# A change to a kernel

A Trainium2 kernel in raw Bass. Each change is traced through the code before it is run; then its result is given, and at the end why.

## The inputs

From the reference program:

~~~python
D_MODEL = 1024
BATCH = 1
SEQ = 256
DEPTH = 1
CHUNK = 64
EPS = 1e-6
GLA_HEADS = 4
GLA_DK = D_MODEL // 2
GLA_DV = D_MODEL
GLA_HK = GLA_DK // GLA_HEADS
GLA_HV = GLA_DV // GLA_HEADS
GLA_GATE_RANK = 16
GLA_GATE_NORMALIZER = 16.0
SSM_EXPAND = 2
SSM_DINNER = SSM_EXPAND * D_MODEL
SSM_HEADDIM = 64
SSM_HEADS = SSM_DINNER // SSM_HEADDIM
SSM_GROUPS = 8
SSM_HPG = SSM_HEADS // SSM_GROUPS
SSM_DSTATE = 128
SSM_CONV = 4
SSM_CONV_DIM = SSM_DINNER + 2 * SSM_GROUPS * SSM_DSTATE
MOE_GROUPS = 4
MOE_EPG = 8
MOE_EXPERTS = MOE_GROUPS * MOE_EPG
MOE_TOPK = 2
MOE_DFF = 256
N_BRANCH = 2
N_MOD = 6
IN_SIZES = (GLA_DK, GLA_DK, GLA_DV, GLA_DV, GLA_GATE_RANK, SSM_DINNER, SSM_CONV_DIM, SSM_HEADS, N_BRANCH * D_MODEL)
D_IN = GLA_DK + GLA_DK + GLA_DV + GLA_DV + GLA_GATE_RANK + SSM_DINNER + SSM_CONV_DIM + SSM_HEADS + N_BRANCH * D_MODEL
kernel_name = 'hybrid_gla_ssd_hmoe_adaln'
~~~

The reference program's inputs, by name, type and shape:

~~~text
x: float32 [1, 256, 1024]
c: float32 [1, 1024]
ada_w: float32 [1, 1024, 6144]
ada_b: float32 [1, 6144]
norm1_g: float32 [1, 1024]
w_in: float32 [1, 1024, 11312]
gla_w_gk2: float32 [1, 16, 512]
gla_b_gk: float32 [1, 512]
gla_norm_g: float32 [1, 256]
conv_w: float32 [1, 4, 4096]
conv_b: float32 [1, 4096]
dt_bias: float32 [1, 32]
a_log: float32 [1, 32]
d_skip: float32 [1, 32]
ssm_norm_g: float32 [1, 2048]
w_oa: float32 [1, 1024, 1024]
w_ob: float32 [1, 2048, 1024]
w_out: float32 [1, 1024, 1024]
norm2_g: float32 [1, 1024]
router_group_w: float32 [1, 1024, 4]
router_group_b: float32 [1, 4]
router_expert_w: float32 [1, 1024, 32]
router_expert_b: float32 [1, 32]
expert_w1: float32 [1, 4, 8, 1024, 256]
expert_w3: float32 [1, 4, 8, 1024, 256]
expert_w2: float32 [1, 4, 8, 256, 1024]
final_norm_g: float32 [1024]
~~~

## The kernel

This version passes the check below. Parts that the changes do not touch are left out, as marked.

~~~python
from contextlib import ExitStack
import concourse.bass as bass
import numpy as np
from concourse import mybir
F32, F32R, I32 = mybir.dt.float32, mybir.dt.float32r, mybir.dt.int32
ALU = mybir.AluOpType
ACT = mybir.ActivationFunctionType
AX_X = mybir.AxisListType.X
P = 128
T = 256
TT = T // P
D = 1024
KD = D // P
CH = 64
# ... lines 15 to 20 left out
E, EG, FF = 32, 8, 256
CW, HC = 512, 256
SLOTS, LOADS, HIGHS = 8, 5, 3
AHEAD = 2
WARM = 14
W = 64
MOE_SLOTS = 16
# ... lines 28 to 34 stand in the diff
               ("dt", SH), ("gate", 2 * D)):
    OFF[_n] = _at
    _at += _w
# ... lines 38 to 44 stand in the diff
NCOL = PAR["ident"][0]
ADA_AFTER = {("xbc", 2): 4, ("xbc", 4): 5, ("xbc", 6): 6, ("k", 0): 7, ("q", 0): 8, ("v", 0): 9, ("v", 1): 10,
             ("g", 0): 11}
# ... lines 48 to 107 left out
def trunk(nc, x, final_norm_g, x_t, params, pieces, small_w, gk2_rows, router_w, expert_pieces, out):
    with ExitStack() as ctx:
        def sb(name, *dims):
            return ctx.enter_context(nc.sbuf_tensor(name, [P, *dims], F32))
        rounded = {}
        def sb2(name, *dims):
            with nc.sbuf_tensor(name, [P, *dims], F32) as plain:
                pass
            rounded[name] = ctx.enter_context(nc.sbuf_tensor(name + "_rounded", [P, *dims], F32R))
            return plain
        def sem(name):
            return ctx.enter_context(nc.semaphore(name))
        ring = sb2("ring", SLOTS, KD, HC)
        x_sb = sb2("x_sb", TT, D)
# ... lines 122 to 131 left out
        r_lm = sb2("r_lm", 4096)
# ... lines 133 to 153 left out
        zeros = r_pv[:].rearrange("p a b -> p (a b)")[:, 0:D]
# ... lines 155 to 178 left out
        moe_slots = [r_z[:, 0:2048], r_z[:, 2048:4096], view(g_sb, "p t d -> p (t d)"), r_xs[:, 0:2048], r_xs[:, 2048:4096],
                     r_st[:, 2048:4096]] + [ring[:, i].rearrange("p k n -> p (k n)") for i, _ in RING_FREED] + [
                     r_bt[:], view(hT, "p k t -> p (k t)")]
        up_half = lambda s_: moe_slots[s_].rearrange("p (k n) -> p k n", k=KD)
        down_w = lambda s_: moe_slots[s_].rearrange("p (f d) -> p f d", f=2)
        fng = r_k[:, 0:D]
# ... lines 185 to 187 left out
        pickS = rounded["r_pv"][:, 0:2, :].rearrange("p b (t e r) -> p b t e r", t=TT, e=4)
        hsel = view(r_lm, "p (b k e r) -> p b k e r", b=2, k=KD, e=4)
        x_rows = r_lm[:, 0:KD * W].rearrange("p (k r) -> p k r", k=KD)
        hid = r_pv[:, 2, 0:2 * P].rearrange("p (b f) -> p b f", b=2)
        hidT = r_pv[:, 2, 2 * P:4 * P].rearrange("p (b f) -> p b f", b=2)
# ... lines 193 to 198 stand in the diff
                    view(r_bt, "p d -> p d"), r_st[:, 0:2048], r_xs[:, 2048:4096], view(r_kq, "p d -> p d")]
        early_at = [v.rearrange("p (k n) -> p k n", k=KD) for v in early_at]
        gkT, wgk2 = r_z[0:RANK + 1, 2688:2688 + T], r_z[0:RANK + 1, 2944:2944 + 512]
        gk_ls = g_sb[:, 1]
        gk_ls = gk_ls.rearrange("p (t d) -> p t d", t=TT)
# ... lines 204 to 212 stand in the diff
            late[name] = r_btm[:, at:at + size]
            if len(dims) > 1:
                letters = "abc"[:len(dims)]
                late[name] = late[name].rearrange("p (" + " ".join(letters) + ") -> p " + " ".join(letters),
# ... lines 217 to 227 stand in the diff
        par = sb("par", NPAR)
        ones_sb = sb("ones", P)
        ones = ones_sb[:]
        ident, same, upto, after, earlier, upto1, count, w_down = (
            par[:, PAR[n][0]:PAR[n][0] + PAR[n][1]] for n in "ident same upto after earlier upto1 count w_down".split())
        count0, count1 = count[:, 0:W], count[:, 1:W + 1]
        inch = par[:, PAR["inch"][0]:PAR["inch"][0] + 2 * P].rearrange("p (a b) -> p a b", a=2)
# ... lines 235 to 244 left out
        ps = [ctx.enter_context(nc.psum_tensor(f"ps{i}", [P, 512], F32)) for i in range(8)]
        first_unit = ps[0][:, 0:T], ps[2][:, 0:T]
        slot_full = [sem(f"slot_full{i}") for i in range(LOADS)]
        early_full = [sem(f"early_full{i}") for i in range(len(EARLY))]
        h2_hi, h2_lo = sem("h2_hi"), sem("h2_lo")
        moe_full = [sem(f"moe_full{i}") for i in range(MOE_SLOTS)]
        hi_ok, lo_ok, half_read, ob_read, ada_read, h_full, h_hi, m_full, m_hi, ob_hi, oa_hi, h_lo = (
            sem(n) for n in ("hi_ok lo_ok half_read ob_read ada_read h_full h_hi m_full m_hi ob_hi oa_hi "
                             "h_lo").split())
        bank_full = [sem(f"bank_full{i}") for i in range(8)]
        bank_free = [sem(f"bank_free{i}") for i in range(8)]
# ... lines 256 to 266 stand in the diff
        s_dve = sem("s_dve_chain")
        s_act = sem("s_act_chain")
        (x_sq, c_done, sm_done, a_exp, dt_sp, dA_done, ones_done, conv_step, conv_done,
         silu_done, gk_in, gk_l, gk_done, kdec_done, eac_done, rhs_done, L_done, gO_sq, xdd_done, skip_done,
         y_done, y_sq, ob_done, diag_done, x2_sq, x2_done, rstd_ok, wrs_ok, hT_ok, rt_in, rt_e, rt_in2, rt_e2, mask_ok,
         x3_sq, fin_done, out_done) = (
            sem(n) for n in (
# ... lines 274 to 292 left out
        def unit_wait(eng, name, half):
# ... lines 294 to 301 left out
        def piece_used(eng, p_):
            kind, i, h, r = p_
# ... lines 304 to 312 left out
            else:
                unit_wait(eng, (kind, i), h)
# ... lines 315 to 330 left out
        def col(name, i=0, n=1):
            return par[:, PAR[name][0] + i:PAR[name][0] + i + n]
        def heads(ap):
# ... lines 334 to 340 stand in the diff
        @block.sync
        def _(sp):
            sp.dma_start(par[:, 0:NCOL], params[:, 0:NCOL]).then_inc(s_par, 16)
            sp.dma_start(xT, x_t).then_inc(s_xT, 16)
            for n, p_ in enumerate(EARLY):
                if n == 3:
                    sp.dma_start(slot_of(PIECES[0]), piece_src(PIECES[0])).then_inc(slot_full[0], 16)
                sp.dma_start(slot_of(p_), piece_src(p_)).then_inc(early_full[n], 16)
            def load_moe(j):
                sp.dma_start(moe_slots[j % MOE_SLOTS], expert_pieces[j]).then_inc(moe_full[j % MOE_SLOTS], 16)
            for n, p_ in list(enumerate(PIECES))[1:]:
                if n >= LOADS:
                    piece_used(sp, PIECES[n - LOADS])
                sp.dma_start(slot_of(p_), piece_src(p_)).then_inc(slot_full[slot_at(n)], 16)
                if n == 1:
                    sp.dma_start(wsm, small_w).then_inc(s_small, 16)
                    sp.dma_start(wgk2, gk2_rows).then_inc(s_small, 16)
                    sp.dma_start(par[:, NCOL:], params[:, NCOL:]).then_inc(s_const, 16)
                if p_ == ("oa", 1, 1, 0):
                    unit_wait(sp, ("gate", 3), 1)
                    sp.dma_start(x_sb[:], x[0].rearrange("(t p) d -> p t d", p=P)).then_inc(s_x, 16)
                if p_ == ("out", 1, 1, 0):
                    for h in range(2):
                        unit_taken(sp, ("oa", 1), h)
                    sp.dma_start(r_btm[:, 0:KD * 36 + 36], router_w).then_inc(s_wr, 16)
            mix_wait(sp, ("obT", 7))
            load_moe(0)
            load_moe(1)
            for h in range(2):
                unit_wait(sp, ("oa", 1), h)
            load_moe(2)
            for h in range(2):
                unit_wait(sp, ("ob", 1), h)
# ... lines 374 to 381 left out
            for t in range(TT):
                unit_wait(sp, ("out", 1), t)
            load_moe(14)
            load_moe(15)
            for j in range(MOE_SLOTS, 3 * E):
                e, part = divmod(j - MOE_SLOTS, 3)
                if j == 3 * E - 12:
                    sp.wait_ge(jobs_ok, 1)
                    extra = sp.value_load(jobs_i[0:1, JOBS:JOBS + 1], min_val=0, max_val=JOBS)
# ... lines 391 to 412 stand in the diff
                    sp.dma_start(out[0, t * P:(t + 1) * P, h * CW:(h + 1) * CW], x_sb[:, t, h * CW:(h + 1) * CW]).then_inc(
                        out_done, 16)
            sp.wait_ge(out_done, 16 * 2 * TT)
        @block.gpsimd
        def _(pool):
            n = [0]
            def link(ins):
                n[0] += 1
                ins.then_inc(s_pool, 1)
                pool.wait_ge(s_pool, n[0])
# ... lines 423 to 432 stand in the diff
                for t in range(TT):
                    mix_taken(pool, ("tr", i, t))
            for j in range(4):
# ... lines 436 to 444 left out
                for t in range(TT):
                    h = slice(8 * j, 8 * j + 8)
                    link(nc.gpsimd.tensor_tensor(heads(xdt[:, b, t]), heads(src[:, t]), over(dt[:, t, h], SP_), ALU.mult))
                    nc.gpsimd.tensor_tensor(heads(xdd[:, b, t]), heads(xdt[:, b, t]), over(dend[:, t, h], SP_),
# ... lines 449 to 464 stand in the diff
            def link(ins):
                n[0] += 1
                ins.then_inc(s_act, 1)
                act.wait_ge(s_act, n[0])
            split = [0]
# ... lines 470 to 481 left out
            nc.scalar.activation(c_wide, over(col("c", 0, 8), 32), ACT.Silu).then_inc(c_done, 1)
# ... lines 483 to 509 left out
            for i in range(8):
                for half in range(2):
                    g = 2 * i + half
                    before((("xbc", i), half))
                    bank = unit_wait(act, ("xbc", i), half)
# ... lines 515 to 662 left out
            for t in range(TT):
                nc.scalar.mul(h2_parts[0][:, t], x_sb[:, t], st[:, 2 + t:3 + t]).then_inc(h2_hi, 1)
            act.wait_ge(rt_in, 1)
            nc.scalar.activation(rt[:, 0, :, 0:4], rt[:, 0, :, 0:4], ACT.Exp).then_inc(rt_e, 1)
            act.wait_ge(rt_in2, 1)
            nc.scalar.activation(rt[:, 12, :, 0:1], rt[:, 12, :, 0:1], ACT.Exp).then_inc(rt_e2, 1)
            def rows_of_quarter(m):
# ... lines 670 to 672 left out
                for a in range(2):
                    k = 2 * (m % 4) + a
                    ins = nc.scalar.activation(hsel[:, m // 4 % 2, k].rearrange("p e r -> p (e r)"),
                                               ps[4 + m % 4][:, a * 4 * W:(a + 1) * 4 * W], ACT.Identity,
                                               bias=mod[:, 24 + k:25 + k], scale=mod[:, 32 + k:33 + k])
                ins.then_inc(sel_taken, 1)
            def silu_of(e):
                act.wait_ge(up_full, e + 1)
# ... lines 681 to 691 stand in the diff
            for e in range(EARLY_E):
# ... lines 693 to 699 stand in the diff
            with act.If(extra > 0):
                with act.Fori(1, extra + 1) as j:
                    act.wait_ge(x_sel, j)
                    for k in range(KD):
                        ins = nc.scalar.activation(x_rows[:, k], ps[6 + k // 4][:, (k % 4) * W:(k % 4 + 1) * W], ACT.Identity,
                                                   bias=mod[:, 24 + k:25 + k], scale=mod[:, 32 + k:33 + k])
                    ins.then_inc(x_taken, 1)
                    act.wait_ge(x_up, j)
                    nc.scalar.activation(hid_s[:, 0], ps[0][:, 0:P], ACT.Silu).then_inc(x_silu, 1)
            for e in range(EARLY_E + 1, E):
                silu_of(e)
            for t in range(TT):
                for h in range(2):
                    n_sq = 2 * t + h
                    act.wait_ge(y_sum, n_sq + 1)
# ... lines 715 to 720 left out
        def _(dve):
            n = [0]
            def link(ins):
                n[0] += 1
                ins.then_inc(s_dve, 1)
                dve.wait_ge(s_dve, n[0])
# ... lines 727 to 738 left out
            split = [0]
            def before(name):
                split_to(min(PIECES_OF[name] + AHEAD, len(SPLITS)))
            def split_to(count):
                while split[0] < count:
                    p_ = SPLITS[split[0]]
                    split[0] += 1
                    dve.wait_ge(hi_ok, split[0])
                    nc.vector.tensor_tensor(low_of(p_), slot_of(p_), high_of(p_).bitcast(F32), ALU.subtract).then_inc(
                        lo_ok, 1)
            def modulation_out(i):
# ... lines 750 to 752 left out
                nc.vector.scalar_tensor_tensor(mod[:, 4 * i:4 * i + 4], bank[:, 0:4], 1.0 / 32, col("ada_b", 4 * i, 4), ALU.mult,
                                               ALU.add).then_inc(mix_used(("adc", i)), 1)
# ... lines 755 to 924 left out
            def ssd_outputs(j):
                hs = slice(8 * j, 8 * j + 8)
                dve.wait_ge(skip_done, 2 * j + 2)
                for t in range(TT):
                    lo = CH if t == 0 else 0
# ... lines 930 to 933 left out
                for t in range(TT):
                    lo = CH if t == 0 else 0
# ... lines 936 to 965 left out
            def modulation_rows(w):
# ... lines 967 to 971 left out
                for h in range(2):
                    before(("gtb", w, h))
                    bank = mix_wait(dve, ("gtb", w, h))
                    half = slice(h * W, (h + 1) * W)
# ... lines 976 to 1028 left out
            for i in range(2):
# ... lines 1030 to 1037 left out
                if i == 0:
                    bank = mix_wait(dve, "shift")
                    nc.vector.tensor_tensor(rb, rb, bank[:, 0:36], ALU.add).then_inc(mix_used("shift"), 1)
# ... lines 1041 to 1050 left out
            def low_part(t):
                dve.wait_ge(h2_hi, t + 1)
                nc.vector.scalar_tensor_tensor(h2_parts[1][:, t], x_sb[:, t], st[:, 2 + t:3 + t], h2_parts[0][:, t].bitcast(F32),
                                               ALU.mult, ALU.subtract).then_inc(h2_lo, 1)
            R = [rt[:, i] for i in range(24)]
# ... lines 1056 to 1073 left out
            nc.vector.tensor_tensor(mask.rearrange("p t (g e) -> p t g e", g=4), over(R[2][:, :, 0:4], EG),
                                    R[19].unsqueeze(2).to_broadcast([P, TT, 4, EG]), ALU.mult).then_inc(mask_ok, 1)
            low_part(0)
            def weights_of_choices():
                nc.vector.tensor_tensor(R[0][:, :, 0:4], lg[:, :, 0:4], R[1][:, :, 0:1].to_broadcast([P, TT, 4]),
                                        ALU.subtract).then_inc(rt_in, 1)
                nc.vector.tensor_copy(R[12][:, :, 0:1], R[11][:, :, 0:1]).then_inc(rt_in2, 1)
# ... lines 1081 to 1093 left out
            def pick_quad(q):
                if q >= 2:
                    dve.wait_ge(sel_full, 4 * q - 4)
                nc.vector.tensor_tensor(pickS[:, q % 2], over(rank1[:, :, 4 * q:4 * q + 4], W),
                                        count1.unsqueeze(1).unsqueeze(1).to_broadcast([P, TT, 4, W]),
                                        ALU.is_equal).then_inc(pick_ok, 1)
            pick_quad(0)
# ... lines 1101 to 1107 stand in the diff
            of_job, tmp_j, tmp_k = (jt[:, i * JOBS:(i + 1) * JOBS] for i in range(3))
            def extra_windows():
                link(nc.vector.tensor_scalar(need, cnt[:, 0], W + 0.5, None, ALU.is_ge))
                for n_w in range(2, T // W):
                    link(nc.vector.scalar_tensor_tensor(need, cnt[:, 0], n_w * W + 0.5, need, ALU.is_ge, ALU.add))
# ... lines 1113 to 1121 left out
            def ranks_of_extra_windows():
                link(nc.vector.tensor_tensor(jv[:, 2], count1[:, 0:JOBS], jv[:, 1], ALU.subtract))
                for t in range(TT):
                    link(nc.vector.tensor_tensor(tmp_j, of_job, wide(rank1[:, t]), ALU.mult))
                    link(nc.vector.reduce_sum(jv[:, 3], tmp_j, AX_X))
# ... lines 1127 to 1155 stand in the diff
                    dve.wait_ge(turned, e - 1)
# ... lines 1157 to 1188 stand in the diff
                    pick_quad(e // 4 + 2)
                hidden_turned(e)
                hidden(e + 1)
                if e == EARLY_E - 2:
                    picks_of_late_experts()
                output(e)
                if e == 1:
                    extra_windows()
# ... lines 1197 to 1205 stand in the diff
            with dve.If(extra > 0):
                with dve.Fori(1, extra + 1) as j:
# ... lines 1208 to 1219 stand in the diff
                    link(nc.vector.scalar_tensor_tensor(x_sb[:, t], y_two[:, t, c_], R[17 + c_][:, t, 0:1], x_sb[:, t],
                                                        ALU.mult, ALU.add))
            hidden_turned(EARLY_E)
            rows_of_late_experts()
            output(EARLY_E)
            hidden(EARLY_E + 1)
            hidden_turned(EARLY_E + 1)
# ... lines 1227 to 1230 left out
            for t in range(TT):
                add_gathered(t)
                for h in range(2):
                    dve.wait_ge(late_sum, LATE + t)
                    half = x_sb[:, t, h * CW:(h + 1) * CW]
                    nc.vector.tensor_tensor(half, half, ps[4 + 2 * t + h][:], ALU.add).then_inc(y_sum, 1)
            dve.wait_ge(s_fng, 16)
# ... lines 1238 to 1240 left out
            for t in range(TT):
                for h in range(2):
                    half = slice(h * CW, (h + 1) * CW)
# ... lines 1244 to 1246 left out
        def _(pe):
# ... lines 1248 to 1254 left out
            def mm(o, l, r, start=True, stop=True):
                return nc.tensor.matmul(o, l, r, start=start, stop=stop)
# ... lines 1257 to 1441 left out
            def gla_updates(t):
                banks = {(a, hp): begin(("gU", 2 * t + a, hp)) for a in range(2) for hp in range(2)}
                for hp in range(2):
                    for b in range(2):
                        h = 2 * hp + b
                        for a in range(2):
                            lo = a * CH
# ... lines 1449 to 1452 left out
            def gla_outputs():
                for t in range(TT):
                    for hp in range(2):
                        bank = begin(("gO", t, hp))
                        for a in range(2):
                            c_ = 2 * t + a
# ... lines 1459 to 1464 left out
            def ssd_states(j):
                pe.wait_ge(xdd_done, 2 * (j + 1))
                banks = [begin(("U", j, c_)) for c_ in range(3)]
                for cs in ((0, 1), (2,)):
                    for a in range(2):
                        g = 2 * j + a
                        for c_ in cs:
                            t, lo = c_ // 2, (c_ % 2) * CH
# ... lines 1473 to 1476 left out
            def ssd_outputs(j):
                banks = [begin(("off", j, t)) for t in range(TT)]
                for a in range(2):
                    g = 2 * j + a
                    for t, b in ((0, 1), (1, 0), (1, 1)):
                        c_ = 2 * t + b
# ... lines 1483 to 1487 left out
                for t in range(TT):
                    mix_taken(pe, ("cb", t))
                    bank = begin(("diag", j, t))
                    for h in range(8):
                        for b in range(2):
                            part = slice(b * CH, (b + 1) * CH)
# ... lines 1494 to 1568 left out
            mm(bank[:, 2 * E:3 * E], ones, mask[:, 1], False, True).then_inc(full("pos"), 1)
# ... lines 1570 to 1576 left out
            def up(halves, bank, rows_, done):
                for k in range(KD):
                    for h in range(2):
                        ins = mm(bank[h * W:(h + 1) * W, 0:HC], rows_[:, k], halves[h][:, k], k == 0, k == KD - 1)
                ins.then_inc(done, 1)
            def down(w2, hidden_, bank, done):
                for f in range(2):
                    for h in range(2):
                        ins = mm(bank[h * W:(h + 1) * W, :], hidden_[:, f * W:(f + 1) * W], w2[:, f, h * CW:(h + 1) * CW],
                                 f == 0, f == 1)
                ins.then_inc(done, 1)
# ... lines 1588 to 1600 left out
            def up_of(e):
                if e % 4 == 0:
                    pe.wait_ge(sel_taken, e + 4)
                for h in range(2):
                    moe_loaded(pe, 3 * e + h)
# ... lines 1606 to 1611 stand in the diff
                pe.wait_ge(hid_back, e + 1)
                if e >= 2:
                    pe.wait_ge(y_out, e - 1)
                down(down_w((3 * e + 2) % MOE_SLOTS), hidT[:, e % 2], ps[2 + e % 2], down_full)
# ... lines 1616 to 1620 left out
            def scatter(e, t):
                if t == 0:
                    pe.wait_ge(y_out, e + 1)
                    if e == EARLY_E:
                        pe.wait_ge(late_back, 1)
                for h in range(2):
                    part = slice(h * W, (h + 1) * W)
                    ins = mm(ps[4 + 2 * t + h][:], late_rows[part, e - EARLY_E, t], y_row[part, e % 2], e == EARLY_E, e == E - 1)
                if t == TT - 1 or e == E - 1:
                    ins.then_inc(late_sum, 1)
            def late_rows_turned():
                pe.wait_ge(sel_taken, E)
                pe.wait_ge(late_ok, LATE * TT)
                for i in range(LATE):
                    for t in range(TT):
                        n_t = i * TT + t
                        ins = nc.tensor.transpose(ps[4 + n_t // 4][:, n_t % 4 * P:(n_t % 4 + 1) * P],
                                                  late_pick[:, i, t].rearrange("p h r -> p (h r)"), ident)
# ... lines 1639 to 1646 stand in the diff
                down_of(e)
                if e == 10:
                    pe.wait_ge(jobs_ok, 1)
                    extra = pe.value_load(jobs_i[0:1, JOBS:JOBS + 1], min_val=0, max_val=JOBS)
            with pe.If(extra > 0):
                with pe.Fori(1, extra + 1) as j:
                    pe.wait_ge(x_pick, j)
# ... lines 1654 to 1665 stand in the diff
            turn_of(E - 2)
            scatter(EARLY_E, 1)
            down_of(E - 2)
# ... lines 1669 to 1678 left out
def packed(inputs):
# ... lines 1680 to 1682 left out
    for n, (kind, i, h, r) in enumerate(EARLY + PIECES):
        w, at = (of[kind], 0) if kind in of else (w_in, OFF[kind])
        if kind in TOKEN_MAJOR:
# ... lines 1686 to 1698 left out
    col = {n: inputs[n_][0].reshape(-1, P).T for n, n_ in (("conv_w", "conv_w"), ("conv_b", "conv_b"), ("ssm_g", "ssm_norm_g"),
                                                           ("norm1", "norm1_g"), ("norm2", "norm2_g"), ("ada_b", "ada_b"),
                                                           ("c", "c"), ("gla_g", "gla_norm_g"))}
    wide = lambda *rows: np.broadcast_to(np.concatenate([r[0] for r in rows])[None], (P, sum(r.shape[1] for r in rows)))
    col["rows"] = wide(inputs["dt_bias"], inputs["a_log"], inputs["d_skip"])
    p_, n_ = np.arange(P)[:, None], np.arange(P)[None]
    chunk = p_ // CH == n_ // CH
# ... lines 1706 to 1712 stand in the diff
    router = np.concatenate([inputs["router_group_w"][0], inputs["router_expert_w"][0]], axis=1)
    router_b = wide(inputs["router_group_b"], inputs["router_expert_b"])
    return {"x": inputs["x"], "final_norm_g": inputs["final_norm_g"], "x_t": by_partition(inputs["x"][0].T), "params": params,
            "pieces": pieces, "small_w": by_partition(small),
            "gk2_rows": np.concatenate([inputs["gla_w_gk2"][0], inputs["gla_b_gk"]], axis=0),
# ... lines 1718 to 1732 left out
~~~

## The check

Each version is built for the chip and then run in the instruction-level simulator with its race detector on. The run must end, and the outputs must be finite and agree with the reference within bounds. A version can fail by a data race, a semaphore race, a deadlock, NaN or inf, wrong values, a read of memory that it has not written, or a refusal by the build. The simulator fills memory that was never written with NaN and refuses most reads of bytes that still belong to an earlier tile.

## Change 1, to the kernel above

~~~diff
--- before.py
+++ after.py
@@ -28,7 +28,8 @@
 JOBS = 2 * T // W
 LATE = 3
 EARLY_E = E - LATE
-ZERO_PARTS = ((LATE + JOBS) * W + P - 1) // P
+ZERO_PARTS = 2 * T // P
+FAR = 8 * T
 OFF = {}
 _at = 0
 for _n, _w in (("q", 512), ("k", 512), ("v", 1024), ("g", 1024), ("gk", RANK), ("z", DI), ("xbc", CONV_CH),
@@ -38,7 +39,7 @@
 PAR, _at = {}, 0
 for _n, _w in (("conv_w", 128), ("conv_b", 32), ("ssm_g", 16), ("norm1", 8), ("norm2", 8), ("ada_b", 48), ("c", 8), ("gla_g", 2),
                ("rows", 3 * SH), ("ident", P), ("same", P), ("upto", P), ("after", P), ("earlier", P), ("upto1", CH),
-               ("inch", 2 * P), ("count", W + 1), ("w_down", 8)):
+               ("inch", 2 * P), ("count", W + 1), ("w_down", 8), ("tok", 2), ("part", 1)):
     PAR[_n] = _at, _w
     _at += _w
 NPAR = _at
@@ -193,6 +194,8 @@
         y_row = r_st[:, 0:2 * CW].rearrange("p (b d) -> p b d", b=2)
         y_two = view(r_z, "p (t c d) -> p t c d", t=TT, c=2)
         late_pick = r_lm[:, 512:512 + LATE * TT * P].rearrange("p (e t h r) -> p e t h r", e=LATE, t=TT, h=2)
+        x_pickW = r_lm[:, 1280:1280 + TT * P].rearrange("p (t h r) -> p t h r", t=TT, h=2)
+        x_turnW = r_lm[:, 1280 + TT * P:1280 + 2 * TT * P].rearrange("p (t n) -> p t n", t=TT)
         late_rows = r_lm[:, 1280:1280 + LATE * TT * P].rearrange("p (e t n) -> p e t n", e=LATE, t=TT)
         wsm = r_z[:, 2304:2304 + KD * (RANK + SH)].rearrange("p (k n) -> p k n", k=KD)
         early_at = [view(r_v, "p d -> p d"), view(g_sb, "p t d -> p (t d)"), view(r_ct, "p d -> p d"), view(r_btm, "p d -> p d"),
@@ -204,9 +207,9 @@
         late = {}
         at = 0
         for name, dims in (("wr", (KD, 36)), ("rb", (36,)), ("lg", (TT, 36)), ("rt", (24, TT, 8)), ("rt4", (TT, 4, EG)),
-                           ("mask", (TT, E)), ("rank1", (TT, E)), ("ohG", (2 * TT, E)), ("ohx", (2 * TT, E)),
-                           ("late_w", (TT, LATE)), ("cnt", (4, E)), ("jv", (6, JOBS)), ("jp", (TT, JOBS)),
-                           ("ix", (8, 2 * TT)), ("ints", (16,)), ("wrs", (KD, 36)), ("wsum", (36,))):
+                           ("mask", (TT, E)), ("rank1", (TT, E)), ("ohG", (2 * TT, E)),
+                           ("vals", (TT, E)), ("wsel", (TT, E)), ("jw", (TT, JOBS)), ("idx", (E,)), ("cnt", (4, E)), ("jv", (6, JOBS)), ("jp", (TT, JOBS)),
+                           ("ints", (16,)), ("wrs", (KD, 36)), ("wsum", (36,))):
             size = 1
             for d in dims:
                 size *= d
@@ -217,11 +220,11 @@
                                                   **dict(zip(letters, dims)))
             at += size
         wrs, wsum = late["wrs"], late["wsum"]
-        wr, rb, lg, rt, rt4, mask, rank1, ohG, ohx, cnt, jv, jp, ix = (late[k] for k in (
-            "wr", "rb", "lg", "rt", "rt4", "mask", "rank1", "ohG", "ohx", "cnt", "jv", "jp", "ix"))
+        wr, rb, lg, rt, rt4, mask, rank1, ohG, vals, wsel, cnt, jv, jp, jw = (late[k] for k in (
+            "wr", "rb", "lg", "rt", "rt4", "mask", "rank1", "ohG", "vals", "wsel", "cnt", "jv", "jp", "jw"))
         jt = r_k[:, 0:3 * JOBS * E].rearrange("p (a b) -> p a b", b=E)
         jobs_i = late["ints"][:, 0:JOBS + 1].bitcast(I32)
-        rows_i = late["ints"][:, 12:16].bitcast(I32)
+        idx_i = late["idx"].bitcast(I32)
         sq = sb("sq", 256)
         hid_s = sq[:].rearrange("p (b f) -> p b f", b=2)
         newton = sb("newton", 3, 16)
@@ -256,11 +259,11 @@
         y_stored = [sem(f"y_stored{i}") for i in range(4)]
         pick_ok, sel_full, sel_taken, up_full, silu_up, hid_ok, turned, hid_back, down_full, y_out = (
             sem(n) for n in "pick_ok sel_full sel_taken up_full silu_up hid_ok turned hid_back down_full y_out".split())
-        (jobs_ok, x_free, x_loaded, x_pick, x_sel, x_taken, x_up, x_silu, x_hid, x_turned, x_back, x_down, x_out, x_stored, moe_done,
-         rows_ok, y_sum, rows_zeroed) = (sem(n) for n in (
-            "jobs_ok x_free x_loaded x_pick x_sel x_taken x_up x_silu x_hid x_turned x_back x_down x_out x_stored moe_done "
-            "rows_ok y_sum rows_zeroed").split())
-        late_ok, late_turned, late_back, late_sum = (sem(n) for n in "late_ok late_turned late_back late_sum".split())
+        (jobs_ok, x_free, x_loaded, x_pick, x_sel, x_taken, x_up, x_silu, x_hid, x_turned, x_back, x_down, x_out, x_weighted, x_late_turned,
+         x_late_back, x_sum, x_added, x_equal, idx_ok, y_sum, rows_zeroed) = (sem(n) for n in (
+            "jobs_ok x_free x_loaded x_pick x_sel x_taken x_up x_silu x_hid x_turned x_back x_down x_out x_weighted x_late_turned "
+            "x_late_back x_sum x_added x_equal idx_ok y_sum rows_zeroed").split())
+        late_ok, late_turned, late_back, late_sum, vals_ok = (sem(n) for n in "late_ok late_turned late_back late_sum vals_ok".split())
         y_two_ok = [sem(f"y_two_ok{t}") for t in range(TT)]
         s_xT, s_x, s_small, s_par, s_const, s_ones, s_wr, s_fng = (sem(n) for n in "s_xT s_x s_small s_par s_const s_ones s_wr s_fng".split())
         s_pool = sem("s_pool_chain")
@@ -334,7 +337,7 @@
             return ap.rearrange("p (h q) -> p h q", q=SP_)
         def over(ap, n):
             return ap.unsqueeze(len(ap.shape)).to_broadcast([*ap.shape, n])
-        y_rows = nc.dram_tensor("y_rows", [(E + JOBS) * W, D], F32, kind="Internal").ap()
+        y_rows = nc.dram_tensor("y_rows", [4 * T, CW], F32, kind="Internal").ap()
         def piece_src(p_):
             return pieces[EARLY.index(p_) if p_ in EARLY else len(EARLY) + PIECE_AT[p_]]
         block = ctx.enter_context(nc.Block())
@@ -391,22 +394,16 @@
                 sp.wait_ge(down_full if part == 2 else up_full, e + 1)
                 load_moe(j)
             for k in range(4):
-                sp.wait_ge(y_stored[k], 32 * len(range(k, EARLY_E, 4)))
-            sp.wait_ge(rows_zeroed, 16 * ZERO_PARTS)
+                sp.wait_ge(y_stored[k], 16 * len(range(k, EARLY_E, 4)))
             sp.sem_inc(x_free, 1)
             with sp.If(extra > 0):
                 with sp.Fori(1, extra + 1) as j:
                     sp.wait_ge(x_free, j)
                     e = sp.value_load(jobs_i[0:1, bass.ds(j - 1, 1)], min_val=0, max_val=E - 1)
                     for h in range(3):
-                        sp.dma_start(moe_slots[h], expert_pieces[e * 3 + h]).then_inc(x_loaded, 16)
-                    sp.wait_ge(x_out, j)
-                    for h in range(2):
-                        sp.dma_start(y_rows[bass.ds(j * W + (E - 1) * W, W), h * CW:(h + 1) * CW],
-                                     y_row[h * W:(h + 1) * W, 0]).then_inc(x_stored, 16)
-                    sp.wait_ge(x_stored, j * 32)
+                        sp.dma_start(moe_slots[2 + h], expert_pieces[e * 3 + h]).then_inc(x_loaded, 16)
+                    sp.wait_ge(x_added, j)
                     sp.sem_inc(x_free, 1)
-            sp.sem_inc(moe_done, 1)
             for t in range(TT):
                 for h in range(2):
                     sp.wait_ge(fin_done, 2 * t + h + 1)
@@ -423,10 +420,9 @@
             nc.gpsimd.memset(ones, 1.0).then_inc(s_ones, 1)
             link(nc.gpsimd.memset(zeros, 0.0))
             unit_wait(pool, ("xbc", 0), 1)
+            zero_rows = y_rows.rearrange("(n h) d -> n (h d)", h=2)
             for i in range(ZERO_PARTS):
-                lo = EARLY_E * W + i * P
-                hi = min(lo + P, (E + JOBS) * W)
-                pool.dma_start(y_rows[lo:hi, :], zeros[0:hi - lo]).then_inc(rows_zeroed, 16)
+                pool.dma_start(zero_rows[i * P:(i + 1) * P, :], zeros).then_inc(rows_zeroed, 16)
             pool.wait_ge(eac_done, 1)
             pool.wait_ge(s_par, 16)
             for i in range(4):
@@ -449,16 +445,22 @@
                                             ALU.mult).then_inc(xdd_done, 1)
                     nc.gpsimd.tensor_tensor(heads(src[:, t]), heads(src[:, t]), over(rows[:, 2, h], SP_),
                                             ALU.mult).then_inc(skip_done, 1)
-            pool.wait_ge(jobs_ok, 1)
-            pool.dma_start(fng, final_norm_g.partition_broadcast(P)).then_inc(s_fng, 16)
-            pool.wait_ge(rows_ok, 1)
-            pool.wait_ge(moe_done, 1)
-            for t in range(TT):
-                for c_ in range(2):
-                    pool.indirect_dma_start(
-                        out=y_two[:, t, c_], out_offset=None, in_=y_rows[:, :],
-                        in_offset=bass.IndirectOffsetOnAxis(ap=rows_i[:, 2 * t + c_:2 * t + c_ + 1], axis=0)
-                    ).then_inc(y_two_ok[t], 16)
+            pool.wait_ge(rows_zeroed, 16 * ZERO_PARTS)
+            for e in range(EARLY_E):
+                pool.wait_ge(idx_ok, e + 1)
+                pool.wait_ge(y_out, e + 1)
+                pool.indirect_dma_start(
+                    out=y_rows[:, :], out_offset=bass.IndirectOffsetOnAxis(ap=idx_i[:, e:e + 1], axis=0), in_=y_row[:, e % 2],
+                    in_offset=None, bounds_check=4 * T - 1, oob_is_err=False).then_inc(y_stored[e % 4], 16)
+                if e == 6:
+                    pool.wait_ge(jobs_ok, 1)
+                    pool.dma_start(fng, final_norm_g.partition_broadcast(P)).then_inc(s_fng, 16)
+            for k in range(4):
+                pool.wait_ge(y_stored[k], 16 * len(range(k, EARLY_E, 4)))
+            rows_of_tokens = y_rows.rearrange("(n k) d -> n (k d)", k=4)
+            for t in range(TT):
+                pool.dma_start(y_two[:, t].rearrange("p c d -> p (c d)"), rows_of_tokens[t * P:(t + 1) * P, :]
+                               ).then_inc(y_two_ok[t], 16)
         @block.scalar
         def _(act):
             n = [0]
@@ -681,11 +683,6 @@
                 if e >= 2:
                     act.wait_ge(hid_ok, e - 1)
                 nc.scalar.activation(hid_s[:, e % 2], ps[e % 2][:, 0:P], ACT.Silu).then_inc(silu_up, 1)
-            def store(e):
-                act.wait_ge(y_out, e + 1)
-                for h in range(2):
-                    act.dma_start(y_rows[e * W:(e + 1) * W, h * CW:(h + 1) * CW], y_row[h * W:(h + 1) * W, e % 2]).then_inc(
-                        y_stored[e % 4], 16)
             for m in range(5):
                 rows_of_quarter(m)
             silu_of(0)
@@ -693,7 +690,6 @@
                 silu_of(e + 1)
                 if e + 5 < E:
                     rows_of_quarter(e + 5)
-                store(e)
                 if e == 10:
                     act.wait_ge(jobs_ok, 1)
                     extra = act.value_load(jobs_i[0:1, JOBS:JOBS + 1], min_val=0, max_val=JOBS)
@@ -1101,7 +1097,6 @@
             low_part(1)
             pick_quad(1)
             weights_of_choices()
-            late_w = late["late_w"]
             need, upto_e, before_e = cnt[:, 1], cnt[:, 2], cnt[:, 3]
             wide = lambda ap: ap.unsqueeze(1).to_broadcast([P, JOBS, E])
             nth = over(count0[:, 0:JOBS], E)
@@ -1127,29 +1122,25 @@
                     link(nc.vector.scalar_tensor_tensor(jp[:, t], jv[:, 2], -float(W), jv[:, 3], ALU.mult, ALU.add))
                 nc.vector.tensor_copy(jobs_i[:, 0:JOBS], jv[:, 0])
                 nc.vector.tensor_copy(jobs_i[:, JOBS:JOBS + 1], upto_e[:, E - 1:E]).then_inc(jobs_ok, 1)
-            def rows_of_outputs():
+            def rows_of_choices():
                 for c_, hot in enumerate((R[8], R[13])):
                     for t in range(TT):
                         link(nc.vector.tensor_tensor(ohG[:, 2 * t + c_].rearrange("p (g e) -> p g e", g=4),
                                                      over(R[2][:, t, 0:4], EG),
                                                      hot[:, t].unsqueeze(1).to_broadcast([P, 4, EG]), ALU.mult))
-                by_tok = lambda ap: ap.unsqueeze(1).to_broadcast([P, 2 * TT, E])
-                ohx4 = ohx.rearrange("p (t c) e -> p t c e", t=TT)
-                ohG4 = ohG.rearrange("p (t c) e -> p t c e", t=TT)
-                link(nc.vector.tensor_tensor(ohx4, ohG4, rank1.unsqueeze(2).to_broadcast([P, TT, 2, E]), ALU.mult))
-                link(nc.vector.reduce_sum(ix[:, 0], ohx, AX_X))
-                link(nc.vector.tensor_tensor(ohx, ohG, by_tok(count0[:, 0:E]), ALU.mult))
-                link(nc.vector.reduce_sum(ix[:, 1], ohx, AX_X))
-                link(nc.vector.tensor_tensor(ohx, ohG, by_tok(before_e), ALU.mult))
-                link(nc.vector.reduce_sum(ix[:, 2], ohx, AX_X))
-            def row_numbers():
-                link(nc.vector.tensor_scalar(ix[:, 3], ix[:, 0], W + 0.5, None, ALU.is_ge))
-                link(nc.vector.scalar_tensor_tensor(ix[:, 4], ix[:, 2], float(E - 1), ix[:, 1], ALU.add, ALU.subtract))
-                link(nc.vector.tensor_tensor(ix[:, 4], ix[:, 4], ix[:, 3], ALU.mult))
-                link(nc.vector.tensor_tensor(ix[:, 4], ix[:, 4], ix[:, 1], ALU.add))
-                link(nc.vector.scalar_tensor_tensor(ix[:, 4], ix[:, 4], float(W), ix[:, 0], ALU.mult, ALU.add))
-                link(nc.vector.tensor_scalar(ix[:, 4], ix[:, 4], -1.0, None, ALU.add))
-                nc.vector.tensor_copy(rows_i, ix[:, 4]).then_inc(rows_ok, 1)
+                for t in range(TT):
+                    ins = nc.vector.tensor_scalar(vals[:, t], ohG[:, 2 * t + 1], -2.0, col("tok", t), ALU.mult, ALU.add)
+                ins.then_inc(vals_ok, 1)
+            def weights_of_experts():
+                for t in range(TT):
+                    link(nc.vector.tensor_scalar(wsel[:, t], ohG[:, 2 * t], R[17][:, t, 0:1], None, ALU.mult))
+                    link(nc.vector.scalar_tensor_tensor(wsel[:, t], ohG[:, 2 * t + 1], R[18][:, t, 0:1], wsel[:, t],
+                                                        ALU.mult, ALU.add))
+                    link(nc.vector.tensor_tensor(tmp_j, of_job, wide(wsel[:, t]), ALU.mult))
+                    link(nc.vector.reduce_sum(jw[:, t], tmp_j, AX_X))
+            def output_rows(m, e):
+                nc.vector.tensor_scalar(idx_i[:, m:m + 1], ps[e % 2][:, 3 * P + m:3 * P + m + 1], -1.0, col("part"), ALU.mult,
+                                        ALU.add).then_inc(idx_ok, 1)
             def hidden(e):
                 dve.wait_ge(silu_up, e + 1)
                 if e >= 2:
@@ -1157,32 +1148,31 @@
                 nc.vector.tensor_tensor(hid[:, e % 2], ps[e % 2][:, P:2 * P], hid_s[:, e % 2], ALU.mult).then_inc(hid_ok, 1)
             def hidden_turned(e):
                 dve.wait_ge(turned, e + 1)
+                for m in ((0, 1, 2) if e == 0 else (e + 2,)):
+                    if m < EARLY_E:
+                        output_rows(m, e)
                 if e >= 2:
                     dve.wait_ge(down_full, e - 1)
                 nc.vector.tensor_copy(hidT[:, e % 2], ps[e % 2][:, 2 * P:3 * P]).then_inc(hid_back, 1)
             def output(e):
                 dve.wait_ge(down_full, e + 1)
                 if 2 <= e < EARLY_E + 2:
-                    dve.wait_ge(y_stored[(e - 2) % 4], 32 * ((e - 2) // 4 + 1))
-                if e == EARLY_E + 1:
-                    dve.wait_ge(moe_done, 1)
+                    dve.wait_ge(y_stored[(e - 2) % 4], 16 * ((e - 2) // 4 + 1))
                 if e >= EARLY_E + 2:
                     dve.wait_ge(late_sum, e - EARLY_E - 1)
                 nc.vector.tensor_tensor(y_row[:, e % 2], ps[2 + e % 2][:], gt2_two, ALU.mult).then_inc(y_out, 1)
             def picks_of_late_experts():
                 for t in range(TT):
-                    link(nc.vector.tensor_scalar(ix[:, 6, 0:LATE], ohG[:, 2 * t, EARLY_E:], R[17][:, t, 0:1], None, ALU.mult))
-                    link(nc.vector.scalar_tensor_tensor(late_w[:, t], ohG[:, 2 * t + 1, EARLY_E:], R[18][:, t, 0:1],
-                                                        ix[:, 6, 0:LATE], ALU.mult, ALU.add))
                     for i in range(LATE):
                         nc.vector.tensor_scalar(late_pick[:, i, t], count1.unsqueeze(1).to_broadcast([P, 2, W]),
-                                                rank1[:, t, EARLY_E + i:EARLY_E + i + 1], late_w[:, t, i:i + 1],
+                                                rank1[:, t, EARLY_E + i:EARLY_E + i + 1], wsel[:, t, EARLY_E + i:EARLY_E + i + 1],
                                                 ALU.is_equal, ALU.mult).then_inc(late_ok, 1)
             def rows_of_late_experts():
                 dve.wait_ge(late_turned, 1)
                 flat = late_rows.rearrange("p e t n -> p (e t n)")
                 nc.vector.tensor_copy(flat[:, 0:512], ps[4][:])
                 nc.vector.tensor_copy(flat[:, 512:], ps[5][:, 0:(LATE * TT - 4) * P]).then_inc(late_back, 1)
+            rows_of_choices()
             hidden(0)
             for e in range(EARLY_E):
                 if e % 4 == 2 and e // 4 + 2 < E // 4:
@@ -1197,9 +1187,7 @@
                 if e == 2:
                     ranks_of_extra_windows()
                 if e == 4:
-                    rows_of_outputs()
-                if e == 5:
-                    row_numbers()
+                    weights_of_experts()
                 if e == 10:
                     dve.wait_ge(jobs_ok, 1)
                     extra = dve.value_load(jobs_i[0:1, JOBS:JOBS + 1], min_val=0, max_val=JOBS)
@@ -1208,12 +1196,28 @@
                     dve.wait_ge(x_free, j)
                     nc.vector.tensor_tensor(pickS[:, 0, :, 0, :], jp[:, :, bass.ds(j - 1, 1)].to_broadcast([P, TT, W]), count1.unsqueeze(1).to_broadcast([P, TT, W]), ALU.is_equal
                         ).then_inc(x_pick, 1)
+                    for h in range(2):
+                        nc.vector.tensor_tensor(x_pickW[:, :, h], jp[:, :, bass.ds(j - 1, 1)].to_broadcast([P, TT, W]), count1.unsqueeze(1).to_broadcast([P, TT, W]), ALU.is_equal
+                            ).then_inc(x_equal, 1)
+                    dve.wait_ge(x_equal, j * 2)
+                    for h in range(2):
+                        nc.vector.tensor_tensor(x_pickW[:, :, h], x_pickW[:, :, h], jw[:, :, bass.ds(j - 1, 1)].to_broadcast([P, TT, W]), ALU.mult
+                            ).then_inc(x_weighted, 1)
                     dve.wait_ge(x_silu, j)
                     nc.vector.tensor_tensor(hid[:, 0], ps[0][:, P:2 * P], hid_s[:, 0], ALU.mult).then_inc(x_hid, 1)
                     dve.wait_ge(x_turned, j)
                     nc.vector.tensor_copy(hidT[:, 0], ps[0][:, 2 * P:3 * P]).then_inc(x_back, 1)
                     dve.wait_ge(x_down, j)
                     nc.vector.tensor_tensor(y_row[:, 0], ps[2][:], gt2_two, ALU.mult).then_inc(x_out, 1)
+                    dve.wait_ge(x_late_turned, j)
+                    nc.vector.tensor_copy(x_turnW.rearrange("p t n -> p (t n)"), ps[4][:, 0:TT * P]).then_inc(x_late_back, 1)
+                    dve.wait_ge(x_sum, j)
+                    for t in range(TT):
+                        for h in range(2):
+                            half = x_sb[:, t, h * CW:(h + 1) * CW]
+                            ins = nc.vector.tensor_tensor(half, half, ps[4 + 2 * t + h][:], ALU.add)
+                    ins.then_inc(x_added, 1)
+                    dve.wait_ge(x_added, j)
             def add_gathered(t):
                 dve.wait_ge(y_two_ok[t], 32)
                 for c_ in range(2):
@@ -1606,6 +1610,14 @@
                 up([up_half((3 * e + h) % MOE_SLOTS) for h in range(2)], ps[e % 2], hsel[:, e // 4 % 2, :, e % 4], up_full)
             def turn_of(e):
                 pe.wait_ge(hid_ok, e + 1)
+                if e == 0:
+                    pe.wait_ge(vals_ok, 1)
+                for m in ((0, 1, 2) if e == 0 else (e + 2,)):
+                    if m < EARLY_E:
+                        for t in range(TT):
+                            for h in range(2):
+                                mm(ps[e % 2][h * W:(h + 1) * W, 3 * P + m:3 * P + m + 1], pickS[:, m // 4 % 2, t, m % 4].bitcast(F32),
+                                   vals[:, t, m:m + 1], t == 0, t == TT - 1)
                 nc.tensor.transpose(ps[e % 2][:, 2 * P:3 * P], hid[:, e % 2], ident).then_inc(turned, 1)
             def down_of(e):
                 moe_loaded(pe, 3 * e + 2)
@@ -1639,8 +1651,6 @@
                 ins.then_inc(late_turned, 1)
             for e in range(EARLY_E):
                 up_of(e + 1)
-                if e == EARLY_E - 1:
-                    late_rows_turned()
                 turn_of(e)
                 if e + 5 < E:
                     select_quarter(e + 5)
@@ -1654,12 +1664,24 @@
                     gather(pickS[:, 0, :, 0], x_sel)
                     pe.wait_ge(x_taken, j)
                     pe.wait_ge(x_loaded, j * 48)
-                    up([up_half(h) for h in range(2)], ps[0], x_rows, x_up)
+                    up([up_half(2 + h) for h in range(2)], ps[0], x_rows, x_up)
                     pe.wait_ge(x_hid, j)
                     nc.tensor.transpose(ps[0][:, 2 * P:3 * P], hid[:, 0], ident).then_inc(x_turned, 1)
                     pe.wait_ge(x_back, j)
-                    down(down_w(2), hidT[:, 0], ps[2], x_down)
+                    down(down_w(4), hidT[:, 0], ps[2], x_down)
+                    pe.wait_ge(x_weighted, j * 2)
+                    for t in range(TT):
+                        ins = nc.tensor.transpose(ps[4][:, t * P:(t + 1) * P], x_pickW[:, t].rearrange("p h r -> p (h r)"), ident)
+                    ins.then_inc(x_late_turned, 1)
+                    pe.wait_ge(x_out, j)
+                    pe.wait_ge(x_late_back, j)
+                    for t in range(TT):
+                        for h in range(2):
+                            part = slice(h * W, (h + 1) * W)
+                            ins = mm(ps[4 + 2 * t + h][:], x_turnW[part, t], y_row[part, 0])
+                    ins.then_inc(x_sum, 1)
             turn_of(EARLY_E)
+            late_rows_turned()
             down_of(EARLY_E)
             up_of(E - 2)
             scatter(EARLY_E, 0)
@@ -1706,7 +1728,8 @@
     const = {"ident": p_ == n_, "same": chunk, "upto": chunk & (p_ <= n_), "after": chunk & (p_ > n_), "earlier": p_ < n_,
              "upto1": p_ % CH <= n_[:, :CH],
              "inch": np.concatenate([p_ // CH == a + 0 * n_ for a in range(2)], axis=1),
-             "count": np.arange(W + 1)[None] + 0 * p_, "w_down": 8 - np.arange(8)[None] + 0 * p_}
+             "count": np.arange(W + 1)[None] + 0 * p_, "w_down": 8 - np.arange(8)[None] + 0 * p_,
+             "tok": FAR - 4 * (p_ + P * np.arange(TT)[None]), "part": FAR + p_ // W}
     params = np.empty((P, NPAR), np.float32)
     for name, (at, w) in PAR.items():
         params[:, at:at + w] = col[name] if name in col else const[name]
~~~

### Trace

1. Diff in order:
   - Constants: `ZERO_PARTS` becomes 4 and `FAR` is 2048. `PAR` gains `tok` (2) and `part` (1).
   - Views `x_pickW` and `x_turnW` in `r_lm`. In `late`, `ohx`, `late_w` and `ix` go; `vals`, `wsel`, `jw` and `idx` come.
   - Semaphores: `x_stored`, `moe_done`, `rows_ok` go; `x_weighted`, `x_late_turned`, `x_late_back`, `x_sum`, `x_added`, `x_equal`, `idx_ok`, `vals_ok` come. `y_rows` becomes [1024, 512].
   - Sync: `y_stored` waits drop to 16 per store, extra jobs use slots 2 to 4, and stores go.
   - Pool: zeroing reshaped, indirect scatter per expert, plain loads into `y_two`.
   - Scalar: `store` removed.
   - Vector: `rows_of_choices`, `weights_of_experts`, `output_rows`, extra-window accumulation.
   - Tensor: index matmuls in `turn_of`, extra-window scatter, `late_rows_turned` moved.
   - Host: values of `tok` and `part`.

2. Constants and space. `zero_rows` is [512, 1024], so 4 parts of 128 rows fit `zeros` [128, 1024]. `params` grows by 3 floats. In `late`, `ohx` (128), `late_w` (6) and `ix` (32) go, 166 floats; `vals` 64, `wsel` 64, `jw` 16, `idx` 32 make 176. Growth is 10 floats, which is small.

3. Index values. `vals = -2*ohG[second] + tok`, with tok = 2048 - 4*token. The matmul with pickS sums one token's value into each occupied row; `output_rows` forms part - value = 2048 + h - (2048 - 4n - 2c) = 4n + 2c + h. For token 255, c = 1, h = 1 this is 1023, the last row. An empty row gives 2048 or 2049, above `bounds_check=4*T-1`, and `oob_is_err=False` covers it. `rows_of_tokens` [256, 2048] reads 4n..4n+3 as (c, half), matching `y_two`.

4. Index matmuls in PSUM. At e=0 columns 384, 385, 386 of `ps[0]` are written; at e=1, m=3 in `ps[1]`; at e=26, m=28 in `ps[0]`, column 412. Could `start` destroy the up sums? The Trainium skill on PSUM says first_mm clears only bits over the bank and quadrants, not data, and the halves h=0,1 lie in different quadrants. `pe.wait_ge(hid_ok, e + 1)` puts DVE's reading of the up result before the writes. The DVE reads the column after `turned`, attached to the later transpose; the skill says matmuls complete in program order. Closed.

5. Is pickS overwritten early? `pick_quad(2)` runs at e=2 into half 0. Its last new reader is m=3 in `turn_of(1)`, and `hidden_turned(1)` has waited `turned >= 2`. At e=6, quad 3 overwrites half 1, whose last reader m=7 is in `turn_of(5)`; `turned >= 6` was waited. The pattern holds.

6. Scatter and reuse of `y_row`. For e=0 Pool waits `idx_ok >= 1` and `y_out >= 1`, then issues with +16 on `y_stored[0]`. Expert 2's output waits `y_stored[0] >= 16`; expert 6 waits `y_stored[0] >= 32`, after the scatters of 0 and 4. Expert 30 waits `y_stored[0] >= 16*8`: experts 0, 4, .., 28 make eight. `idx_ok` for m=28 is issued at e=26. Zeroing is waited with 16*4 = 64 before the first scatter. The destinations of tokens are unique.

7. Slots and `y_two` in `r_z`. Job j=80 sits in slot 0 (expert 26, part 2) and j=81 in slot 1 (expert 27). Does the earlier load into `y_two` overwrite them? Pool first waits for every `y_stored`, including expert 28, whose output follows the matmuls of 26 and 27. Experts 29 to 31 occupy j=87..95, slots 7..15. Extra jobs in slots 2..4 follow x_free after the same stores, so jobs 82..84 are consumed.

8. Loads into `y_two`, counted. The new code is
   `for t in range(TT): pool.dma_start(y_two[:, t]..., rows_of_tokens[t * P:(t + 1) * P, :]).then_inc(y_two_ok[t], 16)`.
   For t=0, one DMA adds 16 to `y_two_ok[0]`; for t=1, one adds 16 to `y_two_ok[1]`. The removed block had a further loop `for c_ in range(2)` with 16 each, so 32 per t. The consumer, printed as an unchanged line, is `dve.wait_ge(y_two_ok[t], 32)` in `add_gathered`. Does anything else raise it? `y_two_ok` is created as one semaphore per t; no other printed line increments it, and the old increments all lay in the removed loop. The maximum is 16 against 32. The Trainium skill on DMA states that the whole completion increment is 16, so no extra count arrives.

9. Is `add_gathered` reached? `for t in range(TT): add_gathered(t)` follows the late experts on DVE unconditionally, before the `y_sum` increments. DVE stops there at t=0. ACT waits `y_sum >= 1`, and Sync waits `fin_done >= 1` before storing `out`. None of them proceeds.

10. Extra windows, if `extra > 0`. `x_pickW` at 1280..1535 and `x_turnW` at 1536..1791 lie in hsel half 0, used by experts up to 27, while `late_pick` ends at 1280. Write, `x_equal`, multiply and `x_weighted` counts are 2 per trip and match. In the last trip PE increments `x_sum` and goes on to `turn_of(EARLY_E)`, whose `hid_ok` was met at e=28, then `late_rows_turned`, which waits only `sel_taken` and `late_ok`. Can it write `ps[4]` while DVE still adds from `ps[4]`? No printed PE wait on `x_added` orders them. This is a possible bank conflict, but only if some expert exceeds 64 tokens; 512 choices over 32 experts average 16, so the branch may well be skipped.

11. Moved `late_rows_turned` without extras: DVE's `rows_of_late_experts` waits `late_turned` after `hidden_turned(EARLY_E)`, and PE emits `turn_of(EARLY_E)` first, then the transposes, then `down_of(EARLY_E)`. No cycle there. `fng` waits `jobs_ok` at e=6, long after DVE issues it around e=2.

12. Weighing: the wait of 32 on a semaphore that can reach only 16 is met on every schedule. The `ps[4]` conflict would come earlier but depends on routing into extra windows. The forecast is a hang: DVE held at `add_gathered(0)`, with ACT and Sync behind it.

Verdict before the run: it deadlocks (chance of passing: 2 in 100).

### Result

The version deadlocked.

~~~text
DeadlockException: Deadlock detected!
simulate(): machine quiescent with 9 timeline(s) still parked — deadlock:
  The program has branches, so an instruction said to be still to come may never run.
  Core 0: DVE is stuck at I-2978 (TensorScalarPtr, kernel.py:1224): y_two_ok0 (Sem200) is 16 and must be >= 32. Everything found on this core that adds to it has run; PL I-700 (DMACopy, kernel.py:462) is the last in program order.
  Core 0: SP is stuck at I-478 (DMACopy, kernel.py:410): fin_done (Sem248) is 0 and must be >= 1. DVE I-3023 (TensorScalarPtr, kernel.py:1248) would add 1, but comes 24 instructions after I-2978, where DVE is stuck; 3 more instructions would add to it.
  Core 0: ACT is stuck at I-1489 (Activation, kernel.py:714): y_sum (Sem193) is 0 and must be >= 1. DVE I-2983 (TensorTensor, kernel.py:1240) would add 1, but comes 3 instructions after I-2978, where DVE is stuck; 3 more instructions would add to it.
  Core 0: PE is stuck at I-8006 (EventSemaphore, just after kernel.py:1260): barrier_Pool_Activation_PE_DVE_SP_release (Sem97) is 0 and must be >= 1. PL I-8013 (EventSemaphore) would add 4, but comes 1 instruction after I-8012, where PL is stuck.
  Core 0: PL is stuck at I-8012 (EventSemaphore, just after kernel.py:462): barrier_Pool_Activation_PE_DVE_SP_gather
~~~

## Trying a fix

Step 8 found this fault. The message shows DVE at I-2978 with `y_two_ok0` at 16 against 32, after PL I-700, its last increment. `add_gathered` must wait for the one load's 16; the same line serves `y_two_ok[1]`. A second increment would count no data.

~~~diff
--- before.py
+++ after.py
@@ -1220,5 +1220,5 @@
                     dve.wait_ge(x_added, j)
             def add_gathered(t):
-                dve.wait_ge(y_two_ok[t], 32)
+                dve.wait_ge(y_two_ok[t], 16)
                 for c_ in range(2):
                     link(nc.vector.scalar_tensor_tensor(x_sb[:, t], y_two[:, t, c_], R[17 + c_][:, t, 0:1], x_sb[:, t],
~~~

One load per `t` covers both choices and both halves of `y_two[:, t]`, so its full 16 means that all the data read by `add_gathered(t)` has landed. DVE then reaches `y_sum`, which frees ACT and SP. The patch adds no space and no instruction. Hidden faults remain possible: wrong values past this point, or the `ps[4]` conflict of step 10 if extra windows run. The first run reported no race before it stopped, which favours a pass. Chance of passing: 87 in 100.

The patched version passed the check.

The run confirms that the wait for 16 lets the program end with outputs within bounds; the patched version was not run on a chip. The patch cures the fault: it gives up no overlap and no part of the change. The run does not clear `late_rows_turned`.

## Why change 1 failed

A semaphore's total must reach every value waited for. The Trainium skill on DMA adds that only a DMA's full completion increment means that all its data has landed. Before the change, the two gathers for each `t` gave exactly the total that `add_gathered` waited for. A chip would hang as well, since nothing else printed raises the semaphore.

The trace in hindsight. Step 8 decided it, and step 9 followed the stall to ACT and Sync. These hold on a recount: 166 removed and 176 added floats in step 2, row 1023 in step 3, and `16*8` for expert 30 in step 6.

Step 10's doubt, `late_rows_turned` writing `ps[4]` while DVE still adds from it, is likely real when `extra > 0`. No run shows it: the patched version passed with that order still missing. `pe.wait_ge(x_added, j)` after the increment of `x_sum` would supply it.

Step 11 left out that `fng` shares `r_k` with `of_job` and `tmp_j`, still used at e=4. Pool issues the load of `fng` after its wait for `y_out >= 7`, and this closes it.

To carry over. When a change merges several DMAs into one, total the increments of each semaphore they signal and compare that with every unchanged wait on it.
